# A change to a kernel

A Trainium2 kernel in Tile for eight cores. Each change is traced through the code before it is run; then its result is given, and at the end why.

## The inputs

From the reference program:

~~~python
D_MODEL = 2048
BATCH = 1
SEQ = 256
DEPTH = 2
CHUNK = 64
N_EVEN = (DEPTH + 1) // 2
N_ODD = DEPTH // 2
A_HEADS = 8
A_DK = 128
A_DV = 128
A_WIDTH = A_HEADS * A_DV
B_GROUPS = 8
B_GROUP_DIM = 128
B_WIDTH = B_GROUPS * B_GROUP_DIM
SGU_BLOCK = 128
AB_IN = 4 * A_WIDTH + 2 * B_WIDTH
AB_MIX = A_WIDTH + B_WIDTH
C_HEADS = 32
C_KV_HEADS = 4
C_GROUP = C_HEADS // C_KV_HEADS
HEAD_DIM = 64
WINDOW = 128
WINDOW_CHUNKS = WINDOW // CHUNK
KW = WINDOW_CHUNKS * CHUNK
QKV_DIM = (C_HEADS + 2 * C_KV_HEADS) * HEAD_DIM
ATTN_SCALE = HEAD_DIM ** -0.5
NUM_BUCKETS = 32
MAX_DISTANCE = 128
D_FF = -(-8 * D_MODEL // (3 * 256)) * 256
EPS = 1e-6
kernel_name = "hybrid_hgrn2_sgu_swa_sink_trunk"
_drawn_inputs = setup_float32
def setup_float32(seed: int = 0) -> dict:
    key = jax.random.key(0)
    ks = jax.random.split(key, 17)
    f32 = jnp.float32
    nrm = lambda k, shape, s: jax.random.normal(k, shape, f32) * s
    return {
        "x": nrm(ks[0], (BATCH, SEQ, D_MODEL), 1.0),
        "mix_norm": 1.0 + nrm(ks[1], (DEPTH, D_MODEL), 0.02),
        "ffn_norm": 1.0 + nrm(ks[2], (DEPTH, D_MODEL), 0.02),
        "final_norm": 1.0 + nrm(ks[3], (D_MODEL,), 0.02),
        "w_ab_in": nrm(ks[4], (N_EVEN, D_MODEL, AB_IN), D_MODEL ** -0.5),
        "a_lb_raw": nrm(ks[5], (N_EVEN, A_HEADS * A_DK), 1.0),
        "a_out_norm": 1.0 + nrm(ks[6], (N_EVEN, A_WIDTH), 0.02),
        "b_v_norm": 1.0 + nrm(ks[7], (N_EVEN, B_WIDTH), 0.02),
        "b_spatial_w": nrm(ks[8], (N_EVEN, B_GROUPS, SGU_BLOCK, SGU_BLOCK), SGU_BLOCK ** -0.5),
        "b_spatial_b": 1.0 + nrm(ks[9], (N_EVEN, B_GROUPS, SGU_BLOCK), 0.1),
        "w_ab_out": nrm(ks[10], (N_EVEN, AB_MIX, D_MODEL), AB_MIX ** -0.5),
        "w_qkv": nrm(ks[11], (N_ODD, D_MODEL, QKV_DIM), D_MODEL ** -0.5),
        "c_sinks": nrm(ks[12], (N_ODD, C_HEADS), 0.5),
        "w_c_out": nrm(ks[13], (N_ODD, C_HEADS * HEAD_DIM, D_MODEL), (C_HEADS * HEAD_DIM) ** -0.5),
        "rel_bias": nrm(ks[14], (NUM_BUCKETS, C_HEADS), 0.5),
        "w_ffn_in": nrm(ks[15], (DEPTH, D_MODEL, 2 * D_FF), D_MODEL ** -0.5),
        "w_ffn_out": nrm(ks[16], (DEPTH, D_FF, D_MODEL), D_FF ** -0.5),
    }
def setup_float32(seed=0):
    import zlib
    import numpy as np
    out = dict(_drawn_inputs(seed))
    spreads = {}
    factors = {'mix_norm': 2.891,
     'ffn_norm': 8.621,
     'final_norm': 25.416,
     'a_out_norm': 18.354,
     'b_v_norm': 22.985,
     'c_sinks': 179.03,
     'b_spatial_b': 3.789,
     'rel_bias': 8.0}
    for name, (base, spread) in spreads.items():
        noise = np.random.default_rng([zlib.crc32(name.encode()), seed]).standard_normal(out[name].shape)
        drawn = base * np.exp(spread * noise) if base else spread * noise
        out[name] = __import__('jax').numpy.asarray(drawn.astype(out[name].dtype))
    for name, factor in factors.items():
        out[name] = (out[name] * factor).astype(out[name].dtype)
    return out
def setup_inputs():
    return {k: jnp.asarray(v).astype(jnp.bfloat16) for k, v in setup_float32(0).items()}
~~~

## The kernel

This version passes the check below.

~~~python
import contextlib
import math
import ml_dtypes
import numpy as np
import concourse.bass as bass
import concourse.tile as tile
from concourse import mybir
BF = mybir.dt.bfloat16
F32 = mybir.dt.float32
ALU = mybir.AluOpType
ACTF = mybir.ActivationFunctionType
AX = mybir.AxisListType
DEP_NOSYNC = mybir.DependencyInfo(mybir.DependencyClass.NoSync, mybir.DependencyReason.DATA)
DEP_SYNC = mybir.DependencyInfo(mybir.DependencyClass.Sync, mybir.DependencyReason.DATA)
D = 2048
FF = 704
EPS = 1e-6
NEG = -1e30
LEVELS = [1, 2, 4, 8, 16, 32, 64]
MAX_WEIGHT_DMAS = 3
def input_shard_spec():
    c = ("core_a", "core_b", "hbm")
    return {
        "ffn_norm": (None, c),
        "final_norm": (c,),
        "a_out_norm": (None, c),
        "b_v_norm": (None, c),
        "b_spatial_w": (None, c, None, None),
        "b_spatial_b": (None, c, None),
        "w_ab_out": (None, None, c),
        "c_sinks": (None, c),
        "w_c_out": (None, None, c),
        "rel_bias": (None, c),
        "w_ffn_out": (None, c, None),
    }
def _bucket(rel):
    n = np.abs(rel)
    nf = np.maximum(n, 1).astype(np.float32)
    large = 8 + (np.log(nf / np.float32(8)) / np.float32(math.log(16)) * np.float32(8)).astype(np.int32)
    large = np.minimum(large, 15)
    return np.where(rel > 0, 16, 0) + np.where(n < 8, n, large)
def _tables():
    bf = ml_dtypes.bfloat16
    eye = np.eye(128, dtype=np.float32)
    s = np.arange(128)[:, None]
    t = np.arange(128)[None, :]
    masks = np.zeros((128, 8, 128), np.float32)
    masks[:, 0] = eye
    for i, m in enumerate(LEVELS):
        masks[:, i + 1] = (s // (2 * m) == t // (2 * m)) & (s % (2 * m) < m) & (t % (2 * m) >= m)
    u = np.arange(320)
    onehot = (np.arange(32)[:, None] == _bucket(127 - u)[None, :]).astype(np.float32)
    return masks.reshape(128, 1024).astype(bf), onehot.astype(bf)
SEM = 160
DMA_ISSUE, DMA_START, DMA_DONE = 390, 1100, 900
SEND_START, SEND_DONE = 600, 700
TABLE_LOAD = 1283
class Base:
    def __init__(self, name, make, tag=None, bufs=1, span=None):
        self.name, self.make, self.tag, self.bufs, self.span = name, make, tag, bufs, span
        self.real = None
        self.writers, self.readers = [], []
        self.uses = 0
    def get(self):
        if self.real is None:
            self.real = self.make()
        return self.real
class Lazy:
    def __init__(self, base, steps=()):
        self.base, self.steps = base, steps
    def _add(self, f):
        return Lazy(self.base, self.steps + (f,))
    def __getitem__(self, key):
        return self._add(lambda a: a[key])
    def rearrange(self, *p, **k):
        return self._add(lambda a: a.rearrange(*p, **k))
    def unsqueeze(self, d):
        return self._add(lambda a: a.unsqueeze(d))
    def to_broadcast(self, sh):
        return self._add(lambda a: a.to_broadcast(sh))
    def get(self):
        a = self.base.get()
        for f in self.steps:
            a = f(a)
        return a
def _get(v):
    if isinstance(v, Lazy):
        return v.get()
    return v
class Op:
    __slots__ = ("eng", "fn", "dur", "kind", "size", "table", "preds", "succs", "first", "touch", "prio", "cls", "end", "start", "npred", "tail", "idx")
class Recorder:
    def __init__(self):
        self.ops = []
        self.cls = 0
        self.tiles = []
    def tile(self, name, make, tag=None, bufs=1, span=None):
        b = Base(name, make, tag, bufs, span)
        if span is not None:
            b.under = [o for o in self.tiles if o.span is not None and o.span[0] < span[1] and span[0] < o.span[1]]
        self.tiles.append(b)
        return Lazy(b)
    def add(self, eng, fn, dur, writes, reads, kind="op", size=0, table=None, after=()):
        op = Op()
        op.eng, op.fn, op.dur, op.kind, op.size, op.table = eng, fn, dur, kind, size, table
        op.cls, op.idx = self.cls, len(self.ops)
        op.preds, op.succs = {}, []
        op.first, op.touch = [], []
        def dep(p, data):
            if p is not op:
                op.preds[p.idx] = op.preds.get(p.idx, False) or data
        for p in after:
            dep(p, False)
        wb, rb = [], []
        for v in reads:
            if isinstance(v, Lazy) and v.base not in rb:
                rb.append(v.base)
        for v in writes:
            if isinstance(v, Lazy) and v.base not in wb:
                wb.append(v.base)
        for b in rb:
            for p in b.writers:
                dep(p, True)
        for b in wb:
            if not b.writers and b.span is not None:
                for o in b.under:
                    for p in o.writers + o.readers:
                        dep(p, True)
            if not b.writers and b.tag is not None:
                op.first.append(b)
            if b.readers:
                for p in b.readers:
                    dep(p, True)
                for p in b.writers:
                    dep(p, False)
                b.writers, b.readers = [op], []
            else:
                for p in b.writers:
                    if p.eng == eng:
                        dep(p, False)
                b.writers.append(op)
        for b in rb:
            if b not in wb:
                b.readers.append(op)
        for b in set(rb + wb):
            b.uses += 1
            op.touch.append(b)
        self.ops.append(op)
        return op
    def run(self, warm):
        ops = self.ops
        for op in ops:
            op.npred = len(op.preds)
            for p in op.preds:
                ops[p].succs.append(op)
        for op in reversed(ops):
            lat = op.dur + (4000 if op.kind == "send" else 2000 if op.kind == "dma" else SEM)
            op.tail = lat + max((o.tail for o in op.succs if o.preds[op.idx]), default=0)
            op.prio = op.tail + op.cls * 1000000
        free = {}
        dma_free = 0.0
        table = None
        live = {}
        released = {}
        sp_next = 0
        sp_order = [o for o in ops if o.eng == "SP"]
        ready = [o for o in ops if o.npred == 0]
        n = 0
        order = []
        while ready:
            best = {}
            for o in ready:
                if o.eng == "SP" and o is not sp_order[sp_next]:
                    continue
                t = free.get(o.eng, 0.0)
                for p, data in o.preds.items():
                    q = ops[p]
                    if data:
                        t = max(t, q.end + (SEM if q.eng != o.eng or q.kind != "op" else 40))
                ok = True
                for b in o.first:
                    if live.get(b.tag, 0) >= b.bufs:
                        ok = False
                    else:
                        rel = released.get(b.tag, [])
                        if len(rel) >= b.bufs - live.get(b.tag, 0) and rel:
                            t = max(t, sorted(rel)[-(b.bufs - live.get(b.tag, 0))] + 100)
                if ok:
                    best.setdefault(o.eng, []).append((t, o))
            choice = None
            for e, c in best.items():
                t0 = min(t for t, _ in c)
                t, o = max(((t, o) for t, o in c if t <= t0 + 60), key=lambda v: (v[1].prio, -v[1].idx))
                if choice is None or t < choice[0]:
                    choice = (t, o)
            assert choice is not None, "no operation can run"
            t, o = choice
            ready.remove(o)
            if o.eng == "PE":
                gap = t - free.get("PE", 0.0)
                if gap > 700:
                    warm((gap - 500) * 0.75)
            dur = o.dur
            if o.eng == "ACT" and o.table is not None and o.table != table:
                table = o.table
                dur += TABLE_LOAD
            free[o.eng] = t + dur
            o.start, o.end = t, t + dur
            if o.kind == "dma":
                dma_free = max(t + DMA_START, dma_free) + o.size
                o.end = dma_free + DMA_DONE
            elif o.kind == "send":
                dma_free = max(t + SEND_START, dma_free) + o.size
                o.end = dma_free + SEND_DONE
            if o.eng == "SP":
                sp_next += 1
            for b in o.first:
                live[b.tag] = live.get(b.tag, 0) + 1
            for b in o.touch:
                b.uses -= 1
                if b.uses == 0 and b.tag is not None:
                    live[b.tag] -= 1
                    released.setdefault(b.tag, []).append(o.end)
            o.fn()
            order.append(o)
            for q in o.succs:
                q.npred -= 1
                if q.npred == 0:
                    ready.append(q)
            n += 1
        assert n == len(ops)
class Eng:
    def __init__(self, rec, name, eng, base, per):
        self.rec, self.name, self.eng, self.base, self.per = rec, name, eng, base, per
    def __call__(self, n, speed=1.0, table=None, after=(), dur=None, rw=False):
        me = self
        class Call:
            def __getattr__(self, method):
                def record(*args, **kw):
                    outs = [kw[k] for k in ("out", "accum_out") if k in kw]
                    rest = list(args)
                    if "out" not in kw:
                        outs.append(rest[0])
                        ins = rest[1:]
                    else:
                        ins = rest
                    ins = ins + [v for k, v in kw.items() if k not in ("out", "accum_out")]
                    if rw:
                        ins = ins + outs
                    def fn():
                        getattr(me.eng, method)(*[_get(a) for a in args], **{k: _get(v) for k, v in kw.items()})
                    d = dur if dur is not None else me.base + n * me.per * speed + (93 if "accum_out" in kw else 0)
                    return me.rec.add(me.name, fn, d, outs, ins, table=table, after=after)
                return record
        return Call()
def kernel(tc, ins, outs):
    nc = tc.nc
    out = outs[0]
    masks_np, onehot_np = _tables()
    t_masks = nc.inline_tensor(masks_np, name="t_masks")
    t_onehot = nc.inline_tensor(onehot_np, name="t_onehot")
    pid = nc.sync.partition_id()
    T = nc.tensor
    rec = Recorder()
    with contextlib.ExitStack() as es:
        cpool = es.enter_context(tc.sbuf_pool(name="const", bufs=1))
        rp = es.enter_context(tc.sbuf_pool(name="recv", bufs=1))
        bpool = es.enter_context(tc.sbuf_pool(name="big", bufs=1))
        apool = es.enter_context(tc.sbuf_pool(name="act", bufs=2))
        pp = es.enter_context(tc.psum_pool(name="ps", bufs=7))
        def bank():
            return rec.tile("bank", lambda: pp.tile([128, 512], F32, name="bank", tag="bank", bufs=7), "bank", 7)
        def bank_bf():
            return rec.tile("bank", lambda: pp.tile([128, 1024], BF, name="bank", tag="bank", bufs=7), "bank", 7)
        def const(shape, dt, name):
            return rec.tile(name, lambda: cpool.tile(shape, dt, name=name))
        def big(shape, dt, name, off):
            size = math.prod(shape[1:]) * (4 if dt == F32 else 2)
            return rec.tile(name, lambda: bpool.tile(shape, dt, name=name, offset=off * 1024), span=(off * 1024, off * 1024 + size))
        def act(shape, dt, name, tag=None, bufs=2):
            tag = tag or name
            return rec.tile(name, lambda: apool.tile(shape, dt, name=name, tag=tag, bufs=bufs), tag, bufs)
        dummy_w = cpool.tile([128, 512], BF, name="dummy_w")
        dummy_b = pp.tile([128, 512], F32, name="dummy_b", tag="dummy", bufs=1)
        def warm(ns):
            for _ in range(int(ns // 262)):
                T.matmul(dummy_b[:], dummy_w[:, 0:128], dummy_w[:], start=True, stop=True)
        wq_list, wq_last, sp_ops = [], [None], []
        def wdma(dst, src, size, throttle=True):
            after = []
            if throttle and len(sp_ops) >= MAX_WEIGHT_DMAS:
                after = [sp_ops[-MAX_WEIGHT_DMAS]]
            def fn():
                i = nc.sync.dma_start(out=_get(dst), in_=src)
                if throttle:
                    if len(wq_list) >= MAX_WEIGHT_DMAS:
                        tc.add_manual_dep(i.ins, wq_list[-MAX_WEIGHT_DMAS].ins.name, DEP_SYNC, reason="throttle")
                    wq_list.append(i)
                if wq_last[0] is not None:
                    tc.add_manual_dep(i.ins, wq_last[0].ins.name, DEP_NOSYNC, reason="order")
                wq_last[0] = i
            o = rec.add("SP", fn, DMA_ISSUE, [dst], [], kind="dma", size=size * 1000)
            for p in after:
                o.preds[p.idx] = True
            if throttle:
                sp_ops.append(o)
            return o
        def mm(out_ap, pairs, n, first=True, last=True, check=False, cost=1.0, after=()):
            def fn():
                o = out_ap.get()
                for i, (l, r) in enumerate(pairs):
                    T.matmul(o, _get(l), _get(r), start=(first and i == 0), stop=(last and i == len(pairs) - 1), skip_group_check=check)
            return rec.add("PE", fn, len(pairs) * max(n * 0.52, 27) * cost, [out_ap], [v for p in pairs for v in p], after=after)
        def tr(items, n=128):
            def fn():
                for o, i, e in items:
                    T.transpose(_get(o), _get(i), _get(e))
            return rec.add("PE", fn, len(items) * 68, [o for o, _, _ in items], [v for _, i, e in items for v in (i, e)])
        recv = {}
        for h in (0, 1):
            for nm, shape, dt in ((f"mixg{h}", [128, 8, 256], BF), (f"xg{h}", [128, 8, 256], BF), (f"xss{h}", [128, 8], F32), (f"yss{h}", [128, 8], F32)):
                recv[nm] = rp.tile(shape, dt, name=nm)
        recv["vss"] = rp.tile([128, 16], F32, name="vss")
        recv_l = {}
        for nm, r in recv.items():
            recv_l[nm] = rec.tile(nm, lambda r=r: r)
        with tc.collective(replica_groups=[list(range(8))], sems=25, shared_outs=[r[:] for r in recv.values()]) as cc:
            sem_i = [0]
            def exchange(name, src, alltoall=False):
                key = name.replace("a2a", "mixg").replace("yg", "xg")
                dst = recv[key]
                def fn():
                    sem = cc.sems[sem_i[0]]
                    sem_i[0] += 1
                    if alltoall:
                        inc = cc.remote_dma_broadcast_einops(dst[:], src.get(), remote_sem=sem, rearrange="R p S f -> S p R f")
                    else:
                        d = dst[:].rearrange("p (r f) -> p r f", r=8) if len(dst.shape) == 2 else dst[:]
                        inc = cc.remote_dma_broadcast_einops(d, src.get(), remote_sem=sem, repeat="R p f -> S p R f")
                    cc.wait_inc(sem, inc, acquire=[dst[:]])
                rec.add("POOL", fn, 60, [recv_l[key]], [src], kind="send", size=1460 if dst.shape[-1] == 256 else 25)
                return recv_l[key]
            V = Eng(rec, "DVE", nc.vector, 70, 1.043)
            S = Eng(rec, "ACT", nc.scalar, 70, 0.834)
            G = Eng(rec, "POOL", nc.gpsimd, 100, 2.0)
            nc.vector.memset(dummy_w[:], 0.0)
            _record(rec, nc, ins, out, const, big, act, bank, bank_bf, wdma, mm, tr, exchange, V, S, G, pid, t_masks, t_onehot)
            E = mybir.EngineType
            with tc.manual_schedule(engines={E.PE, E.Activation, E.DVE, E.Pool}):
                rec.run(warm)
def _record(rec, nc, ins, out, const, big, act, bank, bank_bf, wdma, mm, tr, exchange, V, S, G, pid, t_masks, t_onehot):
    def t1k(name):
        return act([128, 256], F32, name, "t1k", 8)
    def t05(name):
        return act([128, 128], F32, name, "t05", 6)
    rec.cls = 9
    x_src = ins["x"][0].rearrange("(t p) d -> t p d", p=128)
    xt = [big([128, D], BF, f"x{t}", 32 + 4 * t) for t in (0, 1)]
    nrA = const([16, 128], BF, "nrA")
    rec.add("ACT", lambda: nc.scalar.dma_start(out=nrA.get(), in_=ins["mix_norm"][0].rearrange("(k p) -> k p", p=128)), 390, [nrA], [], kind="dma", size=25)
    for t in (0, 1):
        wdma(xt[t][:], x_src[t], 1.56, throttle=False)
    wab_src = ins["w_ab_in"][0].rearrange("(k p) (g c) -> g p k c", p=128, g=6)
    wab = {}
    def load_ab(g):
        for kh in (0, 1):
            w = big([128, 8, 128], BF, f"wab{g}{kh}", g * 4 + kh * 2)
            wdma(w[:], wab_src[g][:, kh * 8:kh * 8 + 8, bass.ds(pid * 128, 128)], 1.46)
            for k in range(8):
                wab[g, kh * 8 + k] = w[:, k, :]
    load_ab(1)
    load_ab(0)
    load_ab(5)
    load_ab(2)
    masks = const([128, 1024], BF, "masks")
    wdma(masks[:], t_masks[:], 0.8, False)
    load_ab(3)
    load_ab(4)
    nrB = const([7, 128], BF, "nrB")
    wdma(nrB[0:2, :], ins["ffn_norm"][0].rearrange("(j p) -> j p", p=128), .01, False)
    wdma(nrB[2:4, :], ins["mix_norm"][1].rearrange("(j p) -> j p", p=128)[bass.ds(pid * 2, 2), :], .01, False)
    wdma(nrB[4:6, :], ins["ffn_norm"][1].rearrange("(j p) -> j p", p=128), .01, False)
    wdma(nrB[6:7, :], ins["a_out_norm"][:, :], .01, False)
    swr = const([128, 128], BF, "swr")
    wdma(swr[:], ins["b_spatial_w"][0, 0], .18, False)
    sbr = const([1, 128], BF, "sbr")
    wdma(sbr[:], ins["b_spatial_b"][0], .01, False)
    vnb = const([128, 128], BF, "vnb")
    wdma(vnb[:], ins["b_v_norm"][0:1, :].to_broadcast([128, 128]), .18, False)
    xown = big([128, 2, 256], BF, "xown", 108)
    wdma(xown[:], ins["x"][0].rearrange("(t p) d -> p t d", p=128)[:, :, bass.ds(pid * 256, 256)], .36, False)
    onehot = const([32, 320], BF, "onehot")
    wdma(onehot[:], t_onehot[:], .06, False)
    relb = const([32, 4], BF, "relb")
    wdma(relb[:], ins["rel_bias"][:, :], .01, False)
    wabo_src = ins["w_ab_out"][0].rearrange("(a s p) n -> p a s n", p=128, a=2)
    wabo = []
    for a in (0, 1):
        w = big([128, 8, 256], BF, f"wabo{a}", 24 + 4 * a)
        wdma(w[:], wabo_src[:, a], 1.58)
        wabo.append(w)
    def load_ffn_in(l, off):
        src = ins["w_ffn_in"][l].rearrange("(k p) (u c) -> u p k c", p=128, u=2)
        a, b = {}, {}
        for u in (0, 1):
            for kh in (0, 1):
                w = big([128, 8, 256], BF, f"wfa{l}{u}{kh}", off + u * 8 + kh * 4)
                wdma(w[:], src[u][:, kh * 8:kh * 8 + 8, bass.ds(pid * FF, 256)], 1.58)
                for k in range(8):
                    for j in (0, 1):
                        a[u, kh * 8 + k, j] = w[:, k, j * 128:j * 128 + 128]
        for kh in range(4):
            ks = slice(kh * 4, kh * 4 + 4)
            w = big([128, 4, 896], BF, f"wfb{l}{kh}", off + 16 + kh * 7)
            wdma(w[:, :, 0:448], src[0][:, ks, bass.ds(pid * FF + 256, 448)], 1.39)
            wdma(w[:, :, 512:896], src[1][:, ks, bass.ds(pid * FF + 256, 384)], 1.19)
            wdma(w[:, :, 448:512], src[1][:, ks, bass.ds(pid * FF + 640, 64)], .37)
            for k in range(4):
                for c in range(7):
                    b[kh * 4 + k, c] = w[:, k, c * 128:c * 128 + 128]
        return a, b
    def load_ffn_out(l, off):
        r = []
        src = ins["w_ffn_out"][l]
        for k in range(6):
            w = big([128, D], BF, f"wfo{l}{k}", off + 4 * k)
            n = 128 if k < 5 else 64
            wdma(w[0:n, :], src[k * 128:k * 128 + n, :], 1.58 * n / 128)
            r.append(w)
        return r
    ones_f = const([128, 128], F32, "ones_f")
    ones_b = const([128, 128], BF, "ones_b")
    eye_b = const([128, 128], BF, "eye_b")
    eye_f = const([128, 128], F32, "eye_f")
    mhalf = const([128, 2], F32, "mhalf")
    warm = const([128, 1], F32, "warm")
    G(0, dur=140).memset(ones_b[:], 1.0)
    G(0, dur=300).affine_select(out=eye_b[:], in_=ones_b[:], pattern=[[-1, 128]], compare_op=ALU.is_equal, fill=0.0, base=0, channel_multiplier=1)
    G(0, dur=140).memset(ones_f[:], 1.0)
    G(0, dur=50).memset(mhalf[:], -0.5)
    S(1, table="softplus").activation(warm[:], ones_f[:, 0:1], ACTF.Softplus)
    V(128).tensor_copy(eye_f[:], eye_b[:])
    kz = []
    for i in (0, 1):
        z = const([128, 256], BF, f"kz{i}")
        G(0, dur=250).memset(z[64 - i * 64:128 - i * 64, :], 0.0)
        kz.append(z)
    wm0 = const([128, 16], F32, "wm0")
    def bcast_diag(r):
        dg = t05("rb_d")
        V(128).tensor_scalar(dg[:], eye_f[:], r[:], None, ALU.mult)
        return dg
    def bcast_mm(dg):
        b_ = bank()
        mm(b_[:, 0:128], [(ones_f[:], dg[:])], 128, cost=4)
        return b_
    def rsqrt_col(ss, scale, n=1):
        m = act([128, n], F32, "rc_m", f"rc_m{n}", 4)
        V(n).tensor_scalar(m[:], ss, scale, EPS, ALU.mult, ALU.add)
        r = act([128, n], F32, "rc_r", f"rc_r{n}", 6)
        G(0, dur=520).tensor_tensor(r[:], m[:], mhalf[:, 0:n], ALU.pow)
        return r
    hT = big([128, 2, 16, 128], BF, "hT", 112)
    bc0 = big([128, 2, 128], F32, "bc0", 126)
    rtok = []
    for t in (0, 1):
        tv = []
        for q in (0, 1):
            tb = bank_bf()
            tr([(tb[:, k * 128:k * 128 + 128], xt[t][:, (q * 8 + k) * 128:(q * 8 + k + 1) * 128], eye_b[:]) for k in range(8)])
            tv.append(tb.rearrange("p (k f) -> p k f", k=8))
        if t == 0:
            tb = bank_bf()
            tr([(tb[:, 0:16], nrA[:], eye_b[0:16, 0:16])])
            V(16).tensor_copy(wm0[:], tb[:, 0:16])
        junk = big([128, D], BF, f"junk{t}", 40)
        ss = act([128, 1], F32, "ss")
        S(2048).activation(junk[:], xt[t][:], ACTF.Square, accum_out=ss[:])
        for q in (0, 1):
            if t == 1 and q == 1:
                for k in range(8):
                    S(128, dur=251).activation(hT[:, t, 8 + k, :], tv[q][:, k, :], ACTF.Copy, scale=wm0[:, 8 + k:9 + k])
            else:
                V(1024).tensor_tensor(hT[:, t, q * 8:q * 8 + 8, :], tv[q], wm0[:, q * 8:q * 8 + 8].unsqueeze(2).to_broadcast([128, 8, 128]), ALU.mult)
        r = rsqrt_col(ss[:], 1.0 / D)
        rtok.append(r)
        S(128).copy(bc0[:, t, :], bcast_mm(bcast_diag(r))[:, 0:128])
    bcv = bc0.rearrange("p t f -> p (t f)")
    def proj_feat(g):
        b_ = bank()
        for q in (0, 1):
            mm(b_[:, 0:256].rearrange("p (t f) -> p t f", t=2), [(wab[g, k], hT[:, :, k, :]) for k in range(q * 8, q * 8 + 8)], 256,
               first=q == 0, last=q == 1, check=True)
        return b_
    def proj_tok(g):
        b_ = bank()
        for t in (0, 1):
            mm(b_[:, t * 128:t * 128 + 128], [(hT[:, t, k, :], wab[g, k]) for k in range(16)], 128)
        return b_
    b_ = proj_feat(1)
    pf = big([128, 256], F32, "pf", 132)
    V(256).tensor_tensor(pf[:], b_[:, 0:256], bcv, ALU.mult)
    sp = t1k("sp")
    S(256, table="softplus").activation(sp[:], pf[:], ACTF.Softplus, scale=-1.0)
    Gc = big([128, 256], F32, "Gc", 127)
    V(256, dur=580).tensor_tensor_scan(Gc[:], ones_f[:, 0:1].to_broadcast([128, 256]), sp[:], 0.0, ALU.mult, ALU.subtract)
    b_ = proj_feat(0)
    pq = big([128, 256], F32, "pq", 133)
    V(256).tensor_tensor(pq[:], b_[:, 0:256], bcv, ALU.mult)
    spq = t1k("spq")
    o_sp = S(256, table="softplus").activation(spq[:], pq[:], ACTF.Softplus, scale=-1.0)
    o_e = S(1, table="exp", after=[o_sp]).activation(warm[:], ones_f[:, 0:1], ACTF.Exp)
    LV = [(i, m) for i, m in enumerate(LEVELS + [128])]
    Dh = {}
    Dt = [big([128, 2, 256], F32, f"Dl{i}", 88 + 2 * i) for i in range(4)]
    for i, m in LV:
        E = G if i in (1, 3, 5) else V
        nb = 128 // m
        gv = Gc.rearrange("p (b s m) -> p b s m", s=2, m=m)
        dv = Dt[i // 2][:, i % 2, :].rearrange("p (b s m) -> p b s m", s=2, m=m)
        mid = gv[:, :, 0, m - 1:m].to_broadcast([128, nb, m])
        E(128).tensor_tensor(dv[:, :, 1, :], gv[:, :, 1, :], mid, ALU.subtract)
        E(128).tensor_tensor(dv[:, :, 0, :], mid, gv[:, :, 0, :], ALU.subtract)
    kd = t1k("kd")
    V(256).tensor_tensor(kd[:], sp[:], pf[:], ALU.add)
    kb = act([128, 256], BF, "kb", bufs=1)
    S(256, table="exp", after=[o_e]).activation(kb[:], kd[:], ACTF.Exp, scale=-1.0)
    eq = t1k("eq")
    o_q = S(256, table="exp", after=[o_e]).activation(eq[:], spq[:], ACTF.Exp, scale=-1.0)
    qb = act([128, 256], BF, "qb", bufs=1)
    V(256).tensor_tensor(qb[:], eq[:], pq[:], ALU.mult)
    El = [big([128, 2, 256], BF, f"El{i}", 96 + i) for i in range(4)]
    Xl = [big([128, 2, 256], BF, f"Xl{i}", 100 + i) for i in range(4)]
    o_x = [o_q]
    for c in range(4):
        o_x.append(S(512, table="exp", after=[o_e]).activation(El[c][:], Dt[c][:], ACTF.Exp))
    for i, m in LV:
        ev = El[i // 2][:, i % 2, :].rearrange("p (b s m) -> p b s m", s=2, m=m)
        xv = Xl[i // 2][:, i % 2, :].rearrange("p (b s m) -> p b s m", s=2, m=m)
        E = G if i in (3, 5) else V
        for side, src in ((0, kb), (1, qb)):
            sv = src.rearrange("p (b s m) -> p b s m", s=2, m=m)
            E(128, speed=.5 if E is V else 1).tensor_tensor(xv[:, :, side, :], ev[:, :, side, :], sv[:, :, side, :], ALU.mult)
    o_g = S(1, table="gelu", after=o_x).activation(warm[:], ones_f[:, 0:1], ACTF.Gelu)
    pv = proj_tok(5)
    gv_ = big([128, 2, 128], F32, "gv_", 128)
    vss = act([128, 2], F32, "vss_", bufs=1)
    for t in (0, 1):
        S(128, dur=251, table="gelu", after=[o_g]).activation(gv_[:, t, :], pv[:, t * 128:t * 128 + 128], ACTF.Gelu, scale=rtok[t][:])
    for t in (0, 1):
        jk = t05("jk")
        S(128).activation(jk[:], gv_[:, t, :], ACTF.Square, accum_out=vss[:, t:t + 1])
    vg = exchange("vss", vss[:])
    pi = proj_tok(2)
    vtok = act([128, 2, 128], BF, "vtok", bufs=1)
    for t in (0, 1):
        S(128, dur=251).activation(vtok[:, t, :], pi[:, t * 128:t * 128 + 128], ACTF.Copy, scale=rtok[t][:])
    att = [[big([128, 4, 128], BF, f"att{t}{q}", 104 + 2 * t + q) for q in (0, 1)] for t in (0, 1)]
    for q in (0, 1):
        for t in (0, 1):
            sl = slice(t * 128, t * 128 + 128)
            b_ = bank()
            for i in range(4):
                lv = q * 4 + i
                if lv == 0:
                    l_, r_ = kb[:, sl], qb[:, sl]
                else:
                    l_ = r_ = Xl[(lv - 1) // 2][:, (lv - 1) % 2, sl]
                mm(b_[:, i * 128:i * 128 + 128], [(l_, r_)], 128)
            V(512).tensor_tensor(att[t][q][:], b_.rearrange("p (l f) -> p l f", l=4),
                                 masks[:, q * 512:q * 512 + 512].rearrange("p (l f) -> p l f", l=4), ALU.mult)
    b_ = bank()
    mm(b_[:, 0:128], [(Xl[3][:, 1, 0:128], Xl[3][:, 1, 128:256])], 128)
    attx = act([128, 128], BF, "attx", bufs=1)
    S(128).copy(attx[:], b_[:, 0:128])
    swT = const([128, 128], BF, "swT")
    tb = bank_bf()
    tr([(tb[:, 0:128], swr[:], eye_b[:])])
    V(128).tensor_copy(swT[:], tb[:, 0:128])
    G(0, dur=100, rw=True).memset(swT[64:128, 0:64], 0.0)
    tb = bank_bf()
    tr([(tb[:, 0:7], nrB[:], eye_b[0:7, 0:7])])
    nrm = const([128, 7], F32, "nrm")
    V(7).tensor_copy(nrm[:], tb[:, 0:7])
    xo = []
    tb = bank_bf()
    tr([(tb[:, (t * 2 + j) * 128:(t * 2 + j + 1) * 128], xown[:, t, j * 128:j * 128 + 128], eye_b[:]) for t in (0, 1) for j in (0, 1)])
    for t in (0, 1):
        xx = act([128, 2, 128], F32, f"xo{t}")
        V(256).tensor_copy(xx[:], tb[:, t * 256:t * 256 + 256].rearrange("p (j f) -> p j f", j=2))
        xo.append(xx)
    pg = proj_tok(3)
    gr = big([128, 2, 128], F32, "gr", 130)
    for t in (0, 1):
        V(128).tensor_scalar(gr[:, t, :], pg[:, t * 128:t * 128 + 128], rtok[t][:], None, ALU.mult)
    th = t1k("th")
    S(256, table="gelu", after=[o_g]).activation(th[:], gr.rearrange("p t f -> p (t f)"), ACTF.Tanh, scale=0.5)
    gw = big([128, 256], F32, "gw", 131)
    V(256, speed=.5).tensor_scalar(th[:], th[:], 0.5, 0.5, ALU.mult, ALU.add)
    V(256).tensor_tensor(gw[:], th[:], gr.rearrange("p t f -> p (t f)"), ALU.mult)
    b_ = proj_feat(4)
    pu = big([128, 256], F32, "pu", 109)
    V(256).tensor_tensor(pu[:], b_[:, 0:256], bcv, ALU.mult)
    ug = big([128, 256], F32, "ug", 129)
    o_u = S(256, table="gelu", after=[o_g]).activation(ug[:], pu[:], ACTF.Gelu)
    S(1, table="exp", after=[o_u]).activation(warm[:], ones_f[:, 0:1], ACTF.Exp)
    vs2 = act([128, 2], F32, "vs2", bufs=1)
    V(16).tensor_reduce(vs2[:], vg.rearrange("p (r t) -> p t r", r=8), AX.X, ALU.add)
    vr = rsqrt_col(vs2[:], 1.0 / 1024, n=2)
    mixg = []
    for t in (0, 1):
        rec.cls = 9 - t
        mx = act([128, 2, 128], BF, "mx")
        b_ = bank()
        pairs = [(att[t][l // 4][:, l % 4, :], vtok[:, t, :]) for l in range(8)]
        if t == 1:
            pairs.append((attx[:], vtok[:, 0, :]))
        mm(b_[:, 0:128], pairs, 128)
        jk = t05("jk")
        os_ = act([128, 1], F32, "os_")
        S(128).activation(jk[:], b_[:, 0:128], ACTF.Square, accum_out=os_[:])
        ro = rsqrt_col(os_[:], 1.0 / 128)
        og = act([128, 128], BF, "og")
        V(128).scalar_tensor_tensor(og[:], b_[:, 0:128], ro[:], gw[:, t * 128:t * 128 + 128], ALU.mult, ALU.mult)
        tb = bank_bf()
        tr([(tb[:, 0:128], og[:], eye_b[:])])
        S(128, dur=251).activation(mx[:, 0, :], tb[:, 0:128], ACTF.Copy, scale=nrm[:, 6:7])
        vn = act([128, 128], BF, "vn")
        V(128).scalar_tensor_tensor(vn[:], gv_[:, t, :], vr[:, t:t + 1], vnb[:], ALU.mult, ALU.mult)
        b_ = bank()
        mm(b_[:, 0:128], [(ones_b[0:1, :], sbr[:]), (vn[:], swT[:])], 128)
        V(128).tensor_tensor(mx[:, 1, :], b_[:, 0:128], ug[:, t * 128:t * 128 + 128], ALU.mult)
        mixg.append(exchange(f"mixg{t}", mx.rearrange("p a f -> p (a f)")))
    rec.cls = 2
    bias1 = const([128, 4, 192], BF, "bias1")
    bias0 = const([128, 4, 128], BF, "bias0")
    for i in (0, 1):
        b_ = bank()
        for g in range(4):
            items = [(b_[:, 0:384].rearrange("p (h k) -> p h k", h=4)[:, :, o], onehot[:, 191 - i * 96 - o:319 - i * 96 - o]) for o in range(g * 24, g * 24 + 24)]
            def fn(items=items):
                for o, l in items:
                    nc.tensor.matmul(o.get(), l.get(), relb[:].get(), start=True, stop=True)
            rec.add("PE", fn, 24 * 27, [b_], [onehot, relb])
        V(384).tensor_copy(bias1[:, :, i * 96:i * 96 + 96], b_[:, 0:384].rearrange("p (h k) -> p h k", h=4))
    V(512, speed=.3).tensor_copy(bias0[:], bias1[:, :, 64:192])
    G(0, dur=250, rw=True).memset(bias0[0:64, :, 64:128], NEG)
    G(0, dur=250, rw=True).memset(bias1[0:64, :, 128:192], NEG)
    G(0, dur=250, rw=True).memset(bias1[64:128, :, 0:64], NEG)
    def residual_send(ps, t, wcol, name, ssname):
        xn = act([128, 2, 128], F32, f"xo{t}")
        V(256).tensor_tensor(xn[:], ps, xo[t][:], ALU.add)
        xw = act([128, 2, 128], BF, "xw")
        for j in (0, 1):
            V(128).tensor_scalar(xw[:, j, :], xn[:, j, :], nrm[:, wcol + j:wcol + j + 1], None, ALU.mult)
        xo[t] = xn
        g = exchange(name, xw.rearrange("p j f -> p (j f)"))
        sq = act([128, 2, 128], BF, "sqx")
        S(256).activation(sq[:], xn[:], ACTF.Square)
        b_ = bank()
        mm(b_[:, 0:1], [(sq[:, j, :], ones_b[:, 0:1]) for j in (0, 1)], 1)
        ssp = act([128, 1], F32, "ssp")
        S(1).copy(ssp[:], b_[:, 0:1])
        sg = exchange(ssname, ssp[:])
        return g, sg
    def out_proj(gath, w, t, wcol):
        b_ = bank()
        for j in (0, 1):
            mm(b_[:, j * 128:j * 128 + 128], [(w(s_, a, j), gath[:, s_, a * 128:a * 128 + 128]) for s_ in range(8) for a in (0, 1)], 128)
        return residual_send(b_[:, 0:256].rearrange("p (j f) -> p j f", j=2), t, wcol, f"xg{t}", f"xss{t}")
    def rstd_bc(sg):
        s_ = act([128, 1], F32, "rb_s")
        V(8).tensor_reduce(s_[:], sg[:], AX.X, ALU.add)
        r = rsqrt_col(s_[:], 1.0 / D)
        b_ = bcast_mm(bcast_diag(r))
        bc = act([128, 128], F32, "rb_b", bufs=4)
        S(128).copy(bc[:], b_[:, 0:128])
        return r, bc
    def kp(k):
        return 64 if k == 5 else 128
    def ffn(xs, wa, wb, wo, t, token_major):
        g, sg = xs
        chain_cls = rec.cls
        xk = [g[:, k // 2, (k % 2) * 128:(k % 2) * 128 + 128] for k in range(16)]
        hid = act([128, 6, 128], BF, "act")
        r, bc = rstd_bc(sg)
        def fused(b_, n, kt, parts=128, upart=0, goff=0, uoff=None):
            rec.cls = chain_cls
            w_ = n * 128
            def v3(a):
                return a.rearrange("p (n f) -> p n f", n=n)
            gs, th, us = t1k("gs"), t1k("th"), t1k("us")
            bcb = bc[0:parts].unsqueeze(1).to_broadcast([parts, n, 128])
            V(w_).tensor_tensor(v3(gs[0:parts, 0:w_]), v3(b_[0:parts, goff:goff + w_]), bcb, ALU.mult)
            S(w_, table="exp").activation(th[0:parts, 0:w_], gs[0:parts, 0:w_], ACTF.Tanh, scale=0.5)
            bcu = bc[upart:upart + parts].unsqueeze(1).to_broadcast([parts, n, 128])
            V(w_).scalar_tensor_tensor(v3(us[0:parts, 0:w_]), v3(b_[upart:upart + parts, uoff:uoff + w_]), 0.5, bcu, ALU.mult, ALU.mult)
            V(w_).scalar_tensor_tensor(gs[0:parts, 0:w_], th[0:parts, 0:w_], 1.0, gs[0:parts, 0:w_], ALU.add, ALU.mult)
            V(w_).tensor_tensor(hid[0:parts, kt:kt + n, :].rearrange("p n f -> p (n f)"), gs[0:parts, 0:w_], us[0:parts, 0:w_], ALU.mult)
            rec.cls = chain_cls - 4
        rec.cls = chain_cls - 4
        for bi in (0, 1):
            b_ = bank()
            for u in (0, 1):
                for j in (0, 1):
                    mm(b_[:, (u * 2 + j) * 128:(u * 2 + j + 1) * 128],
                       [((wa[u, k, j] if bi == 0 else wb[k, u * 4 + j]), xk[k]) for k in range(16)], 128)
            fused(b_, 2, bi * 2, goff=0, uoff=256)
        b_ = bank()
        for u in (0, 1):
            mm(b_[:, u * 128:u * 128 + 128], [(wb[k, u * 4 + 2], xk[k]) for k in range(16)], 128)
        fused(b_, 1, 4, goff=0, uoff=128)
        b_ = bank()
        mm(b_[:, 0:128], [(wb[k, 3], xk[k]) for k in range(16)], 128)
        fused(b_, 1, 5, parts=64, upart=64, goff=0, uoff=0)
        send = act([128, 8, 256], BF, "send", bufs=2)
        for q in range(4):
            b_ = bank()
            if token_major:
                mm(b_[:], [(hid[0:kp(k), k, :], wo[k][0:kp(k), q * 512:q * 512 + 512]) for k in range(6)], 512)
            else:
                for i in range(4):
                    m = q * 4 + i
                    mm(b_[:, i * 128:i * 128 + 128], [(wo[k][0:kp(k), m * 128:m * 128 + 128], hid[0:kp(k), k, :]) for k in range(6)], 128)
            dst = send[:, q * 2:q * 2 + 2, :].rearrange("p s f -> p (s f)")
            rec.cls = chain_cls
            if q % 2 == 0:
                S(512).copy(dst, b_[:])
            else:
                V(512).tensor_copy(dst, b_[:])
            rec.cls = chain_cls - 4
        rec.cls = chain_cls
        return exchange(f"a2a{t}", send[:], alltoall=True)
    rec.cls = 5
    fa0 = load_ffn_in(0, 44)
    fo0 = load_ffn_out(0, 88)
    sinkb = const([128, 4], BF, "sinkb")
    wdma(sinkb[:], ins["c_sinks"][0:1, :].to_broadcast([128, 4]), .06, False)
    finb = const([128, 256], BF, "finb")
    wdma(finb[:], ins["final_norm"][:].unsqueeze(0).to_broadcast([128, 256]), .2, False)
    qkv_src = ins["w_qkv"][0].rearrange("(k p) c -> p k c", p=128)
    wq = []
    for kh in (0, 1):
        w = big([128, 8, 256], BF, f"wq{kh}", 112 + 4 * kh)
        wdma(w[:], qkv_src[:, kh * 8:kh * 8 + 8, bass.ds(pid * 256, 256)], 1.58)
        wq.append(w)
    kvo = (pid // 2) * 64
    wk = big([128, 16, 2, 64], BF, "wk", 120)
    wdma(wk[:, :, 0, :], qkv_src[:, :, bass.ds(kvo + 2048, 64)], 1.46)
    wv = big([128, 16, 64], BF, "wv", 124)
    wdma(wv[:], qkv_src[:, :, bass.ds(kvo + 2304, 64)], 1.46)
    V(1024, speed=.3).tensor_copy(wk[:, :, 1, :], wk[:, :, 0, :])
    wco_src = ins["w_c_out"][0].rearrange("(k p) n -> p k n", p=128)
    wco = []
    for kh in (0, 1):
        w = big([128, 8, 256], BF, f"wco{kh}", 126 + 4 * kh)
        wdma(w[:], wco_src[:, kh * 8:kh * 8 + 8, :], 1.58)
        wco.append(w)
    def stage0(t):
        rec.cls = 9 - t
        return out_proj(mixg[t], lambda s_, a, j: wabo[a][:, s_, j * 128:j * 128 + 128], t, 0)
    xg = [stage0(t) for t in (0, 1)]
    a2a = []
    for t in (0, 1):
        rec.cls = 9 - t
        a2a.append(ffn(xg[t], *fa0, fo0, t, False))
    vtk = []
    def attention(yg, t):
        g, sg = yg
        xk = [g[:, k // 2, (k % 2) * 128:(k % 2) * 128 + 128] for k in range(16)]
        r, bc = rstd_bc(sg)
        bk = bank()
        mm(bk[:, 0:128], [(wk[:, k].rearrange("p a c -> p (a c)"), xk[k]) for k in range(16)], 128)
        bq = bank()
        for j in (0, 1):
            mm(bq[:, j * 128:j * 128 + 128], [(wq[k // 8][:, k % 8, j * 128:j * 128 + 128], xk[k]) for k in range(16)], 128)
        bv = bank()
        mm(bv[:, 0:64], [(xk[k], wv[:, k, :]) for k in range(16)], 64)
        for i in (0, 1):
            p_ = slice(i * 64, i * 64 + 64)
            V(128).tensor_tensor(kz[i][p_, t * 128:t * 128 + 128], bk[p_, 0:128], bc[p_, :], ALU.mult)
        qT = act([128, 2, 128], BF, "qT")
        V(256).scalar_tensor_tensor(qT[:], bq[:, 0:256].rearrange("p (j f) -> p j f", j=2), 0.125,
                                    bc[:].unsqueeze(1).to_broadcast([128, 2, 128]), ALU.mult, ALU.mult)
        vt = act([128, 64], BF, f"vt{t}", bufs=1)
        S(64, dur=200).activation(vt[:], bv[:, 0:64], ACTF.Copy, scale=r[:])
        vtk.append(vt)
        nk = 128 if t == 0 else 192
        bias = bias0 if t == 0 else bias1
        P = act([128, 4, 256], BF, "P", "t2k", 4)
        if t == 1:
            G(0, dur=250).memset(P[:, :, 0:64], 0.0)
        pv0 = 0 if t == 0 else 64
        mx4 = act([128, 4], F32, "mx4")
        lb = []
        for pr in (0, 1):
            b_ = bank()
            lv = b_[:, 0:2 * nk].rearrange("p (h k) -> p h k", h=2)
            mm(b_[:, 0:2 * nk], [(eye_b[:], bias[:, pr * 2:pr * 2 + 2, :].rearrange("p h k -> p (h k)"))], 2 * nk, last=False, check=True)
            for i in (0, 1):
                mm(lv[:, i, :], [(qT[:, pr, :], kz[i][:, t * 64:t * 64 + nk])], nk, first=False, check=True)
            V(2 * nk).tensor_reduce(mx4[:, pr * 2:pr * 2 + 2], lv, AX.X, ALU.max)
            lb.append(lv)
        nm = act([128, 4], F32, "nm")
        V(4).tensor_tensor(nm[:], mx4[:], sinkb[:], ALU.max)
        ng = act([128, 4], F32, "ng")
        V(4).tensor_scalar(ng[:], nm[:], -1.0, None, ALU.mult)
        sm = act([128, 4], F32, "sm")
        V(4).tensor_tensor(sm[:], sinkb[:], nm[:], ALU.subtract)
        den = act([128, 4], F32, "den")
        S(4, table="exp").activation(sm[:], sm[:], ACTF.Exp)
        for h in range(4):
            S(nk + 60, table="exp").activation(P[:, h, pv0:pv0 + nk], lb[h // 2][:, h % 2, :], ACTF.Exp, bias=ng[:, h:h + 1], accum_out=den[:, h:h + 1])
        V(4).tensor_tensor(den[:], den[:], sm[:], ALU.add)
        V(4).reciprocal(den[:], den[:])
        V(4 * nk).tensor_tensor(P[:, :, pv0:pv0 + nk], P[:, :, pv0:pv0 + nk], den[:].unsqueeze(2).to_broadcast([128, 4, nk]), ALU.mult)
        nt = 1 if t == 0 else 2
        tb = bank_bf()
        tr([(tb[:, (h * nt + i) * 128:(h * nt + i + 1) * 128], P[:, h, i * 128:i * 128 + 128], eye_b[:]) for h in range(4) for i in range(nt)])
        PT = act([128, 1024], BF, "PT", "t2k", 4)
        n_ = nt * 512
        S(n_ // 2).copy(PT[:, 0:n_ // 2], tb[:, 0:n_ // 2])
        V(n_ // 2).tensor_copy(PT[:, n_ // 2:n_], tb[:, n_ // 2:n_])
        ob = bank()
        for h in range(4):
            p_ = slice((h % 2) * 64, (h % 2) * 64 + 64)
            mm(ob[p_, (h // 2) * 128:(h // 2) * 128 + 128],
               [((vtk[i] if t == 1 else vtk[0])[:], PT[:, (h * nt + i) * 128:(h * nt + i + 1) * 128]) for i in range(nt)], 128, check=True)
        mx = act([128, 2, 128], BF, "mx")
        S(256).copy(mx.rearrange("p a f -> p (a f)"), ob[:, 0:256])
        return exchange(f"mixg{t}", mx.rearrange("p a f -> p (a f)"))
    fa1 = load_ffn_in(1, 0)
    x1 = []
    for t in (0, 1):
        rec.cls = 9 - t
        b_ = bank()
        mm(b_[:, 0:256], [(eye_b[:], a2a[t][:, r, :]) for r in range(8)], 256)
        yg = residual_send(b_[:, 0:256].rearrange("p (j f) -> p j f", j=2), t, 2, f"yg{t}", f"yss{t}")
        m_ = attention(yg, t)
        x1.append(out_proj(m_, lambda s_, a, j: wco[s_ // 4][:, (s_ % 4) * 2 + a, j * 128:j * 128 + 128], t, 4))
    fo1 = load_ffn_out(1, 44)
    for t in (0, 1):
        rec.cls = 9 - t
        a2 = ffn(x1[t], *fa1, fo1, t, True)
        b_ = bank()
        mm(b_[:, 0:256], [(eye_b[:], a2[:, r, :]) for r in range(8)], 256, last=False, check=True)
        for j in (0, 1):
            mm(b_[:, j * 128:j * 128 + 128], [(xo[t][:, j, :], eye_f[:])], 128, first=False, check=True, cost=4)
        z = act([128, 256], BF, "z")
        V(256).tensor_tensor(z[:], b_[:, 0:256], finb[:], ALU.mult)
        zg = exchange(f"yg{t}", z[:])
        jk = t1k("jk2")
        ssp = act([128, 1], F32, "ssp")
        S(256).activation(jk[:], b_[:, 0:256], ACTF.Square, accum_out=ssp[:])
        sg = exchange(f"yss{t}", ssp[:])
        s_ = act([128, 1], F32, "rb_s")
        V(8).tensor_reduce(s_[:], sg[:], AX.X, ALU.add)
        r = rsqrt_col(s_[:], 1.0 / D)
        o = big([128, D], BF, f"o{t}", 68 + 4 * t)
        V(2048, speed=.27).tensor_scalar(o[:], zg.rearrange("p s f -> p (s f)"), r[:], None, ALU.mult)
        rec.add("SP", lambda t=t, o=o: nc.sync.dma_start(out=out[0, t * 128:t * 128 + 128, :], in_=o.get()), DMA_ISSUE, [], [o], kind="dma", size=1580)
~~~

## The check

Each version is built for the chip and then run in the instruction-level simulator with its race detector on. The run must end, and the outputs must be finite and agree with the reference within bounds. A version can fail by a data race, a semaphore race, a deadlock, NaN or inf, wrong values, a read of memory that it has not written, or a refusal by the build. The simulator fills memory that was never written with NaN and refuses most reads of bytes that still belong to an earlier tile. Tile gives a tile its slot at its first write; tiles of one tag take their slots in the order in which the code first writes them, while other ready work may be reordered; a deadlock over slots is found when the kernel is built.

## Change 1, to the kernel above

~~~diff
--- before.py
+++ after.py
@@ -426,6 +426,8 @@
             w = big([128, D], BF, f"wfo{l}{k}", off + 4 * k)
             n = 128 if k < 5 else 64
             wdma(w[0:n, :], src[k * 128:k * 128 + n, :], 1.58 * n / 128)
+            if n < 128:
+                V(2048, speed=.3).memset(w[n:128, :], 0.0)
             r.append(w)
         return r
     ones_f = const([128, 128], F32, "ones_f")
@@ -676,13 +678,12 @@
         bc = act([128, 128], F32, "rb_b", bufs=4)
         S(128).copy(bc[:], b_[:, 0:128])
         return r, bc
-    def kp(k):
-        return 64 if k == 5 else 128
     def ffn(xs, wa, wb, wo, t, token_major):
         g, sg = xs
         chain_cls = rec.cls
         xk = [g[:, k // 2, (k % 2) * 128:(k % 2) * 128 + 128] for k in range(16)]
         hid = act([128, 6, 128], BF, "act")
+        V(128).memset(hid[64:128, 5, :], 0.0)
         r, bc = rstd_bc(sg)
         def fused(b_, n, kt, parts=128, upart=0, goff=0, uoff=None):
             rec.cls = chain_cls
@@ -717,11 +718,11 @@
         for q in range(4):
             b_ = bank()
             if token_major:
-                mm(b_[:], [(hid[0:kp(k), k, :], wo[k][0:kp(k), q * 512:q * 512 + 512]) for k in range(6)], 512)
+                mm(b_[:], [(hid[:, k, :], wo[k][:, q * 512:q * 512 + 512]) for k in range(6)], 512)
             else:
                 for i in range(4):
                     m = q * 4 + i
-                    mm(b_[:, i * 128:i * 128 + 128], [(wo[k][0:kp(k), m * 128:m * 128 + 128], hid[0:kp(k), k, :]) for k in range(6)], 128)
+                    mm(b_[:, i * 128:i * 128 + 128], [(wo[k][:, m * 128:m * 128 + 128], hid[:, k, :]) for k in range(6)], 128)
             dst = send[:, q * 2:q * 2 + 2, :].rearrange("p s f -> p (s f)")
             rec.cls = chain_cls
             if q % 2 == 0:
~~~

### Trace

1. Hunks in order.
   - `load_ffn_out`: a DVE `memset` of `w[64:128, :]` for k = 5, recorded after that tile's `wdma`. It touches `wfo05` and `wfo15` in pool `big`.
   - `ffn`: `kp` is removed, and a DVE `memset` of `hid[64:128, 5, :]` becomes the first write of tag `act` (2 slots), once in each of four calls.
   - Down projection: both matmul forms now contract 128 partitions for all six k. PSUM banks, send layout and semaphores stay as they were.

2. Arithmetic of the wider contraction. For k = 5 the DMA fills partitions 0:64 of `w` and `fused(b_, 1, 5, parts=64, ...)` fills `hid[0:64, 5, :]`. The other halves are meant to be zero in both operands, so the extra products are 0·0. Start partition 64 and bf16 SBUF memsets are legal on DVE. If the zeros land, the values hold.

3. Are the `hid` writes ordered? The memset is recorded first, so `op.first` takes the tag there. The later hid writes in `fused` are DVE too, and `if p.eng == eng: dep(p, False)` puts them behind it. The matmuls list `hid` as a read and so depend on every writer.

4. The `hid` memset has no predecessors, so all four are ready at time 0. Could they jam the two slots? Priority is `op.tail + op.cls * 1000000`. Layer 0 t=0 (class 9) goes first, then layer 1 t=0 (class 9), each lasting 70 + 133 = 203 ns. Now `live["act"]` is 2, and the two class 8 memsets wait. Layer 0 t=0 finishes with its hid without needing another `act` slot; layer 0 t=1 follows, having a longer tail than layer 1 t=1, and layer 1 t=1 takes the next freed slot. Tight, but it drains.

5. Which predecessors does the `wfo05` memset get? The DMA is recorded first, so `b.writers` is `[DMA]` when the memset arrives. The overlap clause `if not b.writers and b.span is not None` is skipped, so nothing from `b.under` is added. There are no readers, so the else branch runs; the DMA's engine is "SP" and this one is "DVE", so no edge is added either. `memset` has no tile input. The op has `npred` = 0 and is ready at time 0, for layer 1 as well.

6. Run DVE by hand. The two hid memsets end near 406 ns. `eye_f` needs the Pool results at 140 + 300 + 160 = 600 ns, so at 406 ns the best ready op is the `wfo15` memset (class 8), lasting 70 + 2048·1.043·0.3 ≈ 711 ns, to about 1117. `eye_f` follows, then the `wfo05` memset (class 5) near 1320. The x tiles have not landed: the first needs at least 1100 + 1560 + 900 ns. Hence both memsets are emitted in the first microseconds, and their `fn` calls `bpool.tile(..., offset=...)` there.

7. Whose bytes are these? `wfo05` is at 88 + 20 = 108 KiB, spanning 108 to 112. `xown` sits at 108 to 109 and `pu` at 109 to 110, both still unwritten. `wfo15` is at 44 + 20 = 64 to 68 KiB; `wfb00` (60 to 67) and `wfb01` (67 to 74) lie there, also unloaded.
   The `xown` DMA stands on SP after twelve throttled 1.46 µs loads, so it is certainly emitted later than the `wfo05` memset.

8. Consequence. The first write of `wfo05` claims 108 to 112 KiB. `xown`, written later at the same address, must wait until `wfo05` is released, after its last accessor. Those accessors are the layer 0 down-projection matmuls, and also the `wfo05` DMA, which is behind `xown` on SP through the `wq_last` order edges. The matmuls need `xo`, made from `xown`, through `residual_send`. So `xown` waits on `wfo05`, and `wfo05` waits on `xown`.
   The second pair closes likewise: `wfb00` waits for `wfo15`, read only in layer 1, which needs layer 0's use of `wfb00`.

9. Does the recorder stop it earlier? `xown.under` holds only tiles recorded before it, so no edge to `wfo05` exists there. `run` completes, and the cycle is left to the build's slot handling.

10. Weighing. The hid part and the arithmetic close. The weight memset escapes the overlap edges on this fixed schedule, so the circular wait does not depend on timing. Should overlapped placement instead be allowed without waiting, lost zeros or reads of another tile's bytes would follow. The forecast is a deadlock over the bytes at 108 KiB, found at build.

Verdict before the run: it deadlocks (chance of passing: 5 in 100).

### Result

The version deadlocked.

~~~text
concourse.bass_interp.DeadlockException: Deadlock detected!
Tile xown_532 (needed by I-533, InstDMACopy from kernel.py::294) is waiting for a slot of tag 'offset=110592 bytes=1024 bufs=1 align_bytes=32' of pool 'big' (bufs=1); live tiles on the bytes of that tag's free slots: wfo05_162.
Tile pu_603 (needed by I-604, InstTensorTensor from kernel.py::251) is waiting for a slot of tag 'offset=111616 bytes=1024 bufs=1 align_bytes=32' of pool 'big' (bufs=1); live tiles on the bytes of that tag's free slots: wfo05_162.
If tiles on the same bytes must be live at the same time, give one of them other bytes, for example with offset= or a larger ring window.
Core 0, ins I-535, InstDMACopy from kernel.py::294 deadlocked waiting for instruction I-533, InstDMACopy from kernel.py::294 to start in instruction I-535
Core 0, ins I-548, InstDMACopy from kernel.py::294 deadlocked waiting for instruction I-535, InstDMACopy from kernel.py::294 to start in instruction I-548
Core 0, ins I-606, InstMatmult from kernel.py::317 deadlocked waiting for instruction I-533, InstDMACopy from kernel.py::294 to complete in instruction I-606
Core 0, ins I-607, InstMatmult from kernel.py::317 deadlocked waiting for instruction I-533, InstDMACopy from kernel.py::294 to complete in instruction I-607
Core 0, ins I-607, InstMatmult from kernel.py::317 deadlocked waiting for instruction I-606, InstMatmult from kernel.py::317 to start in instruction I-607
Core 0, ins I-608, InstMatmult from kernel.py::317 deadlocked waiting for instruction I-533, InstDMACopy from kernels/tile
~~~

## Trying a fix

Steps 5, 7 and 8 found it: `wfo05_162` holds offsets 110592 and 111616, where `xown_532` and `pu_603` wait; the message is cut after I-607. The memset must follow its tile's own DMA, whose overlap edges hold. Both layers share the line.

~~~diff
--- before.py
+++ after.py
@@ -426,7 +426,7 @@
             w = big([128, D], BF, f"wfo{l}{k}", off + 4 * k)
             n = 128 if k < 5 else 64
-            wdma(w[0:n, :], src[k * 128:k * 128 + n, :], 1.58 * n / 128)
+            load = wdma(w[0:n, :], src[k * 128:k * 128 + n, :], 1.58 * n / 128)
             if n < 128:
-                V(2048, speed=.3).memset(w[n:128, :], 0.0)
+                V(2048, speed=.3, after=[load]).memset(w[n:128, :], 0.0)
             r.append(w)
         return r
~~~

The DMA is again the first write of `wfo05` and `wfo15`, emitted after every recorded use of the tiles below, and the memset can only follow. Its rows 64:128 are disjoint from the DMA's. The remaining risk is the early `hid` memset of layer 1, which holds one of two `act` slots; layer 0 then passes through the other one in turn, and its first down projection needs no `t1k` tile. That should drain, so a pass is likely. Chance of passing: 87 in 100.

The patched version passed the check.

The pass confirms the one edge from the DMA. That "The memset must follow its tile's own DMA" is too strong: edges from the memset itself to the earlier tiles' users would do. The patch cures the fault, the zeroing kept; it gives up only issuing the memset before that DMA. `Recorder.add` still skips the overlap edges for a second writer, so the general mend belongs there. The patched version was not run on a chip.

## Why change 1 failed

Of tiles placed by offset on overlapping bytes, Tile keeps the first writes in the order in which the program emits them, and each waits for the last use of the tiles written earlier there. `run` emitted the `wfo05` memset before the first write of `xown`, so `xown` waits for the last use of `wfo05`, and that use needs `xown`. The recorder can avoid this by emitting the first write of `wfo05` after the uses of `xown` and `pu`. `Recorder.add` supplies that order through `b.under`, but only for writes recorded before any other writer of the tile. In the kernel before change 1, `wfo05` and `wfo15` had one writer each, the DMA, so that test covered them.

On a chip. The build stops while the instructions are being ordered, so no program exists and nothing reaches a chip.

The trace in hindsight. The forecast was right. Step 5 decided it, by noticing that a second writer on another engine receives neither overlap edges nor a same-engine edge; steps 7 and 8 turned that into the circle. One number in step 6 is off. The `affine_select` on Pool reads `ones_b`, and `run` adds 40 ns between dependent operations of one engine, so `eye_f` is ready at 640 ns at the earliest, not 600. The `wfo15` memset at 406 ns is still chosen first, so the conclusion holds.

The second pair of step 8, `wfb00` against `wfo15`, is not in the printed part of the message; its DMA is ordered behind the `xown` DMA, so it likely had not come up. The patched version covers that pair through the same line of `load_ffn_out`. The pass also settles step 4: the four `hid` memsets drain through two `act` slots, since the patch leaves them as they were. Step 10's alternative of overlapped placement without waiting is excluded by the message.

To carry over. When a write from another engine is added to a tile at a fixed offset that shares bytes with earlier tiles, check that this write itself, not only the first recorded one, is ordered after the earlier tiles' users, by its own edges or through a write that has them.
